# A change to a kernel

A Trainium2 kernel in Tile. Each change is traced through the code before it is run; then its result is given, and at the end why.

## The inputs

From the reference program:

~~~python
D_MODEL = 1024
BATCH = 1
SEQ = 256
DEPTH = 1
N_HEADS = 8
HEAD_DIM = D_MODEL // N_HEADS
ATTN_WIDTH = N_HEADS * HEAD_DIM
CONV_WIDTH = D_MODEL
CONV_KERNEL = 31
MOBA_BLOCK = 256
MOBA_TOPK = 3
Q_CHUNK = 64
D_FF = -(-8 * D_MODEL // (3 * 256)) * 256
EPS = 1e-6
IN_SPLITS = (CONV_WIDTH, CONV_WIDTH, ATTN_WIDTH, ATTN_WIDTH, ATTN_WIDTH, D_MODEL, D_MODEL)
IN_WIDTH = sum(IN_SPLITS)
kernel_name = 'hybrid_conformer_conv_moba_swiglu'
_first_inputs = setup_inputs
_narrow_inputs = setup_inputs
_drawn_inputs = setup_inputs
def setup_inputs(seed: int = 0) -> dict:
    key = jax.random.key(seed)
    ks = jax.random.split(key, 20)
    f32 = jnp.float32
    def nrm(k, shape, fan_in):
        return jax.random.normal(k, shape, f32) * (fan_in ** -0.5)
    def gain(k, shape):
        return 1.0 + 0.01 * jax.random.normal(k, shape, f32)
    def bias(k, shape):
        return 0.01 * jax.random.normal(k, shape, f32)
    return {
        'x': jax.random.normal(ks[0], (BATCH, SEQ, D_MODEL), f32),
        'norm1_g': gain(ks[1], (DEPTH, D_MODEL)),
        'w_in': nrm(ks[2], (DEPTH, D_MODEL, IN_WIDTH), D_MODEL),
        'dw_w': nrm(ks[3], (DEPTH, CONV_KERNEL, CONV_WIDTH), CONV_KERNEL),
        'dw_b': bias(ks[4], (DEPTH, CONV_WIDTH)),
        'conv_ln_g': gain(ks[5], (DEPTH, CONV_WIDTH)),
        'conv_ln_b': bias(ks[6], (DEPTH, CONV_WIDTH)),
        'w_conv_out': nrm(ks[7], (DEPTH, CONV_WIDTH, D_MODEL), CONV_WIDTH),
        'q_norm_g': gain(ks[8], (DEPTH, HEAD_DIM)),
        'k_norm_g': gain(ks[9], (DEPTH, HEAD_DIM)),
        'w_attn_out': nrm(ks[10], (DEPTH, ATTN_WIDTH, D_MODEL), ATTN_WIDTH),
        'w_out': nrm(ks[11], (DEPTH, D_MODEL, D_MODEL), D_MODEL),
        'norm2_g': gain(ks[12], (DEPTH, D_MODEL)),
        'w_ffn_gate': nrm(ks[13], (DEPTH, D_MODEL, D_FF), D_MODEL),
        'w_ffn_up': nrm(ks[14], (DEPTH, D_MODEL, D_FF), D_MODEL),
        'w_ffn_down': nrm(ks[15], (DEPTH, D_FF, D_MODEL), D_FF),
    }
def setup_inputs(seed=0):
    import zlib
    import numpy as np
    out = dict(_first_inputs(seed))
    spreads = {}
    factors = {'norm1_g': 8.0,
     'dw_b': 7.615,
     'conv_ln_g': 8.0,
     'conv_ln_b': 8.0,
     'q_norm_g': 8.0,
     'k_norm_g': 8.0,
     'norm2_g': 8.0}
    for name, (base, spread) in spreads.items():
        noise = np.random.default_rng([zlib.crc32(name.encode()), seed]).standard_normal(out[name].shape)
        drawn = base * np.exp(spread * noise) if base else spread * noise
        out[name] = __import__('jax').numpy.asarray(drawn.astype(out[name].dtype))
    for name, factor in factors.items():
        out[name] = (out[name] * factor).astype(out[name].dtype)
    return out
def setup_inputs(seed=0):
    out = dict(_narrow_inputs(seed))
    wider = {'dw_b': 4.81, 'conv_ln_g': 7.59, 'conv_ln_b': 7.52, 'norm2_g': 4.64}
    for name, times in wider.items():
        mean = out[name].mean()
        out[name] = (mean + times * (out[name] - mean)).astype(out[name].dtype)
    return out
def setup_inputs(seed=0):
    import zlib
    import numpy as np
    out = dict(_drawn_inputs(seed))
    spreads = {}
    factors = {}
    for name, (base, spread) in spreads.items():
        noise = np.random.default_rng([zlib.crc32(name.encode()), seed]).standard_normal(out[name].shape)
        drawn = base * np.exp(spread * noise) if base else spread * noise
        out[name] = __import__('jax').numpy.asarray(drawn.astype(out[name].dtype))
    for name, factor in factors.items():
        out[name] = (out[name] * factor).astype(out[name].dtype)
    return out
~~~

## The kernel

This version passes the check below. Lines that stand in the diff are not repeated here, as marked.

~~~python
# ... lines 1 to 3 stand in the diff
from concourse import mybir
from concourse.masks import make_identity
# ... lines 6 to 11 stand in the diff
P = 128
D = 1024
S = 256
T = S // P
H = 8
KC = 31
FF = 2816
KD = D // P
KF = FF // P
CW = 512
G = 2
EPS = 1e-6
BIG = 1e30
N_DW = KD * KC
C_G1, C_DB, C_LG, C_LB, C_G2 = (N_DW + KD * i for i in range(5))
# ... lines 27 to 36 stand in the diff
    cst = ctx.enter_context(tc.tile_pool(name="cst", bufs=1))
    wp = ctx.enter_context(tc.tile_pool(name="wp", bufs=1))
    t8 = ctx.enter_context(tc.tile_pool(name="t8", bufs=2))
    sm = ctx.enter_context(tc.tile_pool(name="sm", bufs=2))
# ... lines 41 to 121 stand in the diff
                       allow_small_or_imprecise_dtypes=True)
# ... lines 123 to 348 stand in the diff
    from concourse.bass_utils import run_bass_kernel_spmd
    def cols(w):
        k, n = w.shape
        return w.reshape(k // (G * P), G, P, n // CW, CW).transpose(3, 0, 2, 1, 4)
    def vec(v):
        return v.reshape(-1, P).T
    i = {name: np.asarray(a) for name, a in inputs.items()}
    x = i["x"].reshape(S, D)
    gate, up = i["w_ffn_gate"][0], i["w_ffn_up"][0]
    gu = np.stack([gate.reshape(D, FF // 256, 256), up.reshape(D, FF // 256, 256)], axis=2).reshape(D, 2 * FF)
# ... lines 359 to 369 stand in the diff
        "w_gu": cols(gu),
        "w_dn": cols(i["w_ffn_down"][0]),
    }
    nc = bacc.Bacc("TRN2", target_bir_lowering=False, num_devices=1)
    feed, args = {}, []
    for name, a in arrays.items():
        a = np.ascontiguousarray(a)
        feed[f"in_{name}"] = a
        args.append(nc.dram_tensor(f"in_{name}", a.shape, mybir.dt.from_np(a.dtype), kind="ExternalInput").ap())
    o = nc.dram_tensor("out_0", (S, D), F32, kind="ExternalOutput").ap()
    with tile.TileContext(nc) as tc:
        hybrid_block(tc, *args, o)
    r = run_bass_kernel_spmd(nc, [feed], core_ids=[0])
    return r.results[0]["out_0"].reshape(1, S, D)
~~~

## The check

Each version is built for the chip and then run in the instruction-level simulator with its race detector on. The run must end, and the outputs must be finite and agree with the reference within bounds. A version can fail by a data race, a semaphore race, a deadlock, NaN or inf, wrong values, a read of memory that it has not written, or a refusal by the build. The simulator fills memory that was never written with NaN and refuses most reads of bytes that still belong to an earlier tile. Tile gives a tile its slot at its first write; tiles of one tag take their slots in the order in which the code first writes them, while other ready work may be reordered; a deadlock over slots is found when the kernel is built.

## Change 1, to the kernel above

~~~diff
--- before.py
+++ after.py
@@ -1,3 +1,4 @@
+from collections import defaultdict
 from contextlib import ExitStack
 import concourse.bass as bass
 import concourse.tile as tile
@@ -6,6 +7,7 @@
 from concourse._compat import with_exitstack
 F32 = mybir.dt.float32
 F32R = mybir.dt.float32r
+BF16 = mybir.dt.bfloat16
 AF = mybir.ActivationFunctionType
 ALU = mybir.AluOpType
 PSUM = bass.MemoryType.PSUM
@@ -27,10 +29,16 @@
 C_QG = N_DW + 5 * KD
 C_KG = C_QG + 1
 N_PAR = C_KG + 1
-RAW_BUFS = 6
-SPL_BUFS = 7
-DMA_AHEAD = 12
-SPLIT_AHEAD = 6
+RAW_BUFS = 5
+SPL_BUFS = 8
+AHEAD = 6
+TAPS = 5
+HEAD_STEP = 3
+WARM = 8
+class Chunk:
+    def __init__(self, name, w, lhs, nk, done):
+        self.name, self.w, self.lhs, self.nk, self.done = name, w, lhs, nk, done
+        self.acc = None
 @with_exitstack
 def hybrid_block(ctx: ExitStack, tc: tile.TileContext, x, xT, par, w_in, w_co, w_ao, w_o, w_gu, w_dn, out):
     nc = tc.nc
@@ -41,81 +49,63 @@
     ps = ctx.enter_context(tc.tile_pool(name="ps", bufs=1, space=PSUM))
     early = ctx.enter_context(ExitStack())
     ea = early.enter_context(tc.tile_pool(name="ea", bufs=1))
-    pieces = []
-    for w, order, nk in (
-        (w_in, (2, 0, 3, 1, 4, 6, 8, 5, 7, 9, 10, 11, 12, 13), KD),
-        (w_ao, (0, 1), KD),
-        (w_co, (0, 1), KD),
-        (w_o, (0, 1), KD),
-        (w_gu, range(FF // 256), KD),
-        (w_dn, (0, 1), KF),
-    ):
-        for c in order:
-            pieces += [w[c, g] for g in range(nk // G)]
+    ctx.enter_context(tc.manual_schedule())
+    def bank(name, *shape):
+        return ps.tile([P, *shape], F32, tag="tr", bufs=4, name=name)
+    slots = []
+    jobs, late = defaultdict(list), defaultdict(list)
+    def add(*chunks):
+        n = chunks[0].nk // G
+        parts = [range(n)] if len(chunks) == 1 else [range(n // 2), range(n // 2, n)]
+        for part in parts:
+            for c in chunks:
+                slots.extend((c, g) for g in part)
     raw, hi, lo = {}, {}, {}
-    at = {"dma": 0, "split": 0, "use": 0}
+    at = {"dma": 0, "split": 0}
     def stream_dma(upto):
-        while at["dma"] < min(upto, len(pieces)):
+        while at["dma"] < min(upto, len(slots)):
             i = at["dma"]
+            c, g = slots[i]
             raw[i] = wp.tile([P, G, CW], F32, tag="raw", bufs=RAW_BUFS, name=f"raw{i}")
-            nc.sync.dma_start(raw[i], pieces[i])
+            nc.sync.dma_start(raw[i], c.w[g])
             at["dma"] += 1
     def stream_split(upto):
-        while at["split"] < min(upto, len(pieces)):
+        while at["split"] < min(upto, len(slots)):
             i = at["split"]
-            stream_dma(i + 1)
             hi[i] = wp.tile([P, G, CW], F32R, tag="whi", bufs=SPL_BUFS, name=f"whi{i}")
             lo[i] = wp.tile([P, G, CW], F32R, tag="wlo", bufs=SPL_BUFS, name=f"wlo{i}")
             r = raw.pop(i)
             nc.scalar.copy(hi[i], r)
             nc.vector.tensor_sub(lo[i], r, hi[i].bitcast(F32))
             at["split"] += 1
-    side = []
-    def drain(n):
-        for _ in range(min(n, len(side))):
-            side.pop(0)()
-    def chunk(lhs, nk, per_piece=0, t_outer=False):
-        xh, xl = lhs
-        acc = [ps.tile([P, CW], F32, tag="mm", bufs=4, name=f"mm{at['use']}_{t}") for t in range(T)]
-        n = nk // G
-        first = at["use"]
-        mine = []
-        for g in range(n):
-            i = first + g
-            stream_dma(i + DMA_AHEAD)
-            stream_split(i + SPLIT_AHEAD)
-            if not t_outer:
-                for j in range(G):
-                    k = g * G + j
-                    for t in range(T):
-                        mm(acc[t], xh, xl, i, j, k, t, nk)
-                hi.pop(i), lo.pop(i)
-            drain(per_piece)
-        at["use"] += n
-        return acc
-    def mm(a, xh, xl, i, j, k, t, nk):
-        tok = slice(t * P, (t + 1) * P)
-        nc.tensor.matmul(a, xh[:, k, tok], hi[i][:, j, :], start=(k == 0), stop=False)
-        nc.tensor.matmul(a, xh[:, k, tok], lo[i][:, j, :], start=False, stop=False)
-        nc.tensor.matmul(a, xl[:, k, tok], hi[i][:, j, :], start=False, stop=(k == nk - 1))
     def pair(name):
         return (
             t8.tile([P, KD, S], F32R, tag="t8h", name=name + "h"),
             t8.tile([P, KD, S], F32R, tag="t8l", name=name + "l"),
         )
+    def mm3(c, i, g, t):
+        xh, xl = c.lhs()
+        tok = slice(t * P, (t + 1) * P)
+        for j in range(G):
+            k = g * G + j
+            nc.tensor.matmul(c.acc[t], xh[:, k, tok], hi[i][:, j, :], start=(k == 0), stop=False)
+            nc.tensor.matmul(c.acc[t], xh[:, k, tok], lo[i][:, j, :], start=False, stop=False)
+            nc.tensor.matmul(c.acc[t], xl[:, k, tok], hi[i][:, j, :], start=False, stop=(k == c.nk - 1))
     prm = cst.tile([P, N_PAR], F32, name="prm")
     nc.scalar.dma_start(prm, par)
     xt = ea.tile([P, KD, S], F32, tag="vs", name="xt")
-    nc.sync.dma_start(xt[:, 0:2, :], xT[:, 0:2, :])
-    stream_dma(1)
-    nc.sync.dma_start(xt[:, 2:8, :], xT[:, 2:8, :])
-    stream_dma(5)
     xs = cst.tile([P, T, D], F32, name="xs")
-    nc.scalar.dma_start(xs, x.rearrange("(t p) d -> p t d", p=P))
+    warm = cst.tile([P, CW], BF16, name="warm")
+    nc.vector.memset(warm, 0.0)
+    wps = bank("wps", CW)
+    for _ in range(WARM):
+        nc.tensor.matmul(wps, warm[:, :P], warm, start=True, stop=True)
     ident = cst.tile([P, P], F32, name="ident")
     make_identity(nc, ident)
     mhalf = cst.tile([P, 8], F32, name="mhalf")
     nc.gpsimd.memset(mhalf, -0.5)
+    aT = ea.tile([P, KD, KC - 1 + S], F32, tag="aT", name="aT")
+    nc.gpsimd.memset(aT[:, :, : KC - 1], 0.0)
     dist = cst.tile([P, 3, P], F32, name="dist")
     for b, base in ((0, 0), (1, -P), (2, 0)):
         nc.gpsimd.iota(dist[:, b, :], pattern=[[1, P]], base=base, channel_multiplier=-1,
@@ -123,226 +113,373 @@
     for b in (0, 2):
         nc.gpsimd.affine_select(out=dist[:, b, :], in_=dist[:, b, :], compare_op=ALU.is_ge, fill=-BIG,
                                 base=0, pattern=[[-1, P]], channel_multiplier=1)
-    aT = ea.tile([P, KD, KC - 1 + S], F32, tag="aT", name="aT")
-    nc.gpsimd.memset(aT[:, :, : KC - 1], 0.0)
-    gqs = cst.tile([P, 1], F32, name="gqs")
-    nc.vector.tensor_scalar_mul(gqs, prm[:, C_QG : C_QG + 1], float(P) ** -0.5)
     def rsqrt_mean(o, ss, n, width):
         nc.vector.tensor_scalar(o, ss, 1.0 / n, EPS, op0=ALU.mult, op1=ALU.add)
         nc.gpsimd.tensor_tensor(o, o, mhalf[:, :width], op=ALU.pow)
-    xg = pair("xg")
-    for k in range(KD):
-        g = prm[:, C_G1 + k : C_G1 + k + 1]
-        nc.scalar.activation(xg[0][:, k, :], xt[:, k, :], AF.Copy, scale=g)
-        nc.vector.scalar_tensor_tensor(xg[1][:, k, :], xt[:, k, :], g, xg[0][:, k, :].bitcast(F32),
-                                       op0=ALU.mult, op1=ALU.subtract)
-        if k == 1:
-            stream_split(2)
-    junk = wp.tile([P, D], F32, tag="junk", name="junk")
-    ss = sm.tile([P, T], F32, name="ss")
-    for t in range(T):
-        nc.scalar.activation(junk, xs[:, t, :], AF.Square, accum_out=ss[:, t : t + 1])
+    xg, aoT, yT, mT, hT = {}, {}, {}, {}, {}
     rstd = cst.tile([P, T], F32, name="rstd")
-    rsqrt_mean(rstd, ss, D, T)
+    rhalf = cst.tile([P, T], F32, name="rhalf")
+    rstd2 = cst.tile([P, T], F32, name="rstd2")
+    gqs = cst.tile([P, 1], F32, name="gqs")
     def r1(t):
         return rstd[:, t : t + 1]
-    cacc = ea.tile([P, KD, S], F32, tag="cacc", name="cacc")
+    cacc = {}
+    yt = {}
+    bst = sm.tile([P, T, 4, 6], F32, bufs=1, name="bst")
+    mv = sm.tile([P, T, 2], F32, bufs=1, name="mv")
+    lr = sm.tile([P, T], F32, bufs=1, name="lr")
+    taps = []
     def conv_tap(j, k):
         w = prm[:, j * KC + k : j * KC + k + 1]
         src = aT[:, j, k : k + S]
+        if j not in cacc:
+            both = ea.tile([P, 2, S], F32, tag="cacc", bufs=2, name=f"cacc{j}")
+            cacc[j], cacc[j + 1] = both[:, 0, :], both[:, 1, :]
         if k == 0:
-            nc.vector.tensor_scalar(cacc[:, j, :], src, w, prm[:, C_DB + j : C_DB + j + 1],
+            nc.vector.tensor_scalar(cacc[j], src, w, prm[:, C_DB + j : C_DB + j + 1],
                                     op0=ALU.mult, op1=ALU.add)
         else:
-            nc.vector.scalar_tensor_tensor(cacc[:, j, :], src, w, cacc[:, j, :], op0=ALU.mult, op1=ALU.add)
-    def conv_block(b, gate, up):
+            nc.vector.scalar_tensor_tensor(cacc[j], src, w, cacc[j], op0=ALU.mult, op1=ALU.add)
+    def run_taps(slot, n):
+        for _ in range(min(n, len(taps))):
+            p, k, j = taps.pop(0)
+            conv_tap(2 * p + j, k)
+            if k == KC - 1 and j == 1:
+                jobs[slot + 1].append(lambda: norm_stats(p))
+                if p == KD // 2 - 1:
+                    late[slot + 1].append(norm_scale)
+                    jobs[slot + 2].append(lambda: norm_back(0))
+                    jobs[slot + 3].append(lambda: norm_back(1))
+    def conv_done(p):
+        def done(slot, acc):
+            a = {}
+            def gate():
+                for t in range(T):
+                    sg = sm.tile([P, 256], F32, tag="e0", name=f"csg{p}{t}")
+                    nc.scalar.activation(sg, acc[t][:, :256], AF.Sigmoid, scale=r1(t))
+                    a[t] = sm.tile([P, 256], F32, tag="e1", name=f"ca{p}{t}")
+                    nc.vector.scalar_tensor_tensor(a[t], acc[t][:, 256:], r1(t), sg, op0=ALU.mult, op1=ALU.mult)
+            def turn():
+                tr = bank(f"atr{p}", 2, S)
+                for j in range(2):
+                    for t in range(T):
+                        nc.tensor.transpose(tr[:, j, t * P : (t + 1) * P], a[t][:, j * P : (j + 1) * P], ident)
+                nc.scalar.copy(aT[:, 2 * p : 2 * p + 2, KC - 1 :], tr)
+                taps.extend((p, k, j) for k in range(KC) for j in range(2))
+            jobs[slot + 1].append(gate)
+            jobs[slot + 2].append(turn)
+        return done
+    def norm_stats(p):
+        if not yt:
+            yt[0] = ea.tile([P, T, D], F32, tag="yt", name="yt")
+        tr = bank(f"ytr{p}", T, 256)
         for t in range(T):
-            sg = sm.tile([P, CW], F32, tag="e0", name=f"csg{b}{t}")
-            nc.scalar.activation(sg, gate[t], AF.Sigmoid, scale=r1(t))
-            a = sm.tile([P, CW], F32, tag="e1", name=f"ca{b}{t}")
-            nc.vector.scalar_tensor_tensor(a, up[t], r1(t), sg, op0=ALU.mult, op1=ALU.mult)
-            tr = ps.tile([P, 4, P], F32, tag="tr", bufs=2, name=f"atr{b}{t}")
-            for j in range(4):
-                nc.tensor.transpose(tr[:, j, :], a[:, j * P : (j + 1) * P], ident)
-            o = KC - 1 + t * P
-            nc.scalar.copy(aT[:, 4 * b : 4 * b + 4, o : o + P], tr)
-        for j0 in (0, 2):
-            for k in range(KC):
-                for j in (j0, j0 + 1):
-                    side.append(lambda j=4 * b + j, k=k: conv_tap(j, k))
+            for j in range(2):
+                nc.tensor.transpose(tr[:, t, j * P : (j + 1) * P], cacc[2 * p + j][:, t * P : (t + 1) * P], ident)
+        nc.scalar.copy(yt[0][:, :, p * 256 : (p + 1) * 256], tr)
+        for t in range(T):
+            nc.vector.bn_stats(bst[:, t, p, :], tr[:, t, :])
+    def norm_scale():
+        for t in range(T):
+            nc.vector.bn_aggr(mv[:, t, :], bst[:, t])
+        nc.vector.tensor_scalar_add(lr, mv[:, :, 1], EPS)
+        nc.gpsimd.tensor_tensor(lr, lr, mhalf[:, :T], op=ALU.pow)
+        for t in range(T):
+            nc.vector.tensor_scalar(yt[0][:, t, :], yt[0][:, t, :], mv[:, t, 0:1], lr[:, t : t + 1],
+                                    op0=ALU.subtract, op1=ALU.mult)
+    def norm_back(half):
+        if not yT:
+            yT[0] = pair("y")
+        yh, yl = yT[0]
+        for k2 in (4 * half, 4 * half + 2):
+            tr = bank(f"yb{k2}", 2, S)
+            sl = sm.tile([P, 2, S], F32, tag="u", name=f"sl{k2}")
+            for j in range(2):
+                k = k2 + j
+                for t in range(T):
+                    nc.tensor.transpose(tr[:, j, t * P : (t + 1) * P], yt[0][:, t, k * P : (k + 1) * P], ident)
+                nc.scalar.activation(sl[:, j, :], tr[:, j, :], AF.Silu, bias=prm[:, C_LB + k : C_LB + k + 1],
+                                     scale=prm[:, C_LG + k : C_LG + k + 1])
+            nc.scalar.copy(yh[:, k2 : k2 + 2, :], sl)
+            nc.vector.tensor_sub(yl[:, k2 : k2 + 2, :], sl, yh[:, k2 : k2 + 2, :].bitcast(F32))
+    vs = {}
+    qk = {}
+    def normed(name, b):
+        def done(slot, acc):
+            st = {}
+            def squares():
+                sq = st["sq"] = sm.tile([P, T, 4], F32, tag="sq", name="sq")
+                for t in range(T):
+                    for h in range(4):
+                        junk = sm.tile([P, P], F32, tag="junk", name="junk")
+                        nc.scalar.activation(junk, acc[t][:, h * P : (h + 1) * P], AF.Square, scale=r1(t),
+                                             accum_out=sq[:, t, h : h + 1])
+            def root():
+                m = st["m"] = sm.tile([P, T, 4], F32, tag="m", name="m")
+                rsqrt_mean(m.rearrange("p t h -> p (t h)"), st["sq"].rearrange("p t h -> p (t h)"), P, 8)
+                for t in range(T):
+                    nc.vector.tensor_scalar_mul(m[:, t, :], m[:, t, :], r1(t))
+            def scale():
+                o = qk[name, b] = ea.tile([P, T, CW], F32, tag=name, name=f"{name}{b}")
+                for h in range(4):
+                    for t in range(T):
+                        nc.scalar.activation(o[:, t, h * P : (h + 1) * P], acc[t][:, h * P : (h + 1) * P], AF.Copy,
+                                             scale=st["m"][:, t, h : h + 1])
+            jobs[slot + 1].append(squares)
+            late[slot + 1].append(root)
+            jobs[slot + 2].append(scale)
+        return done
+    def v_done(b):
+        def done(slot, acc):
+            def evac():
+                if not vs:
+                    vs[0] = ea.tile([P, T, D], F32, tag="vs", name="vs")
+                for t in range(T):
+                    nc.scalar.activation(vs[0][:, t, b * CW : (b + 1) * CW], acc[t], AF.Copy, scale=r1(t))
+            jobs[slot + 1].append(evac)
+            for i in range(4):
+                head(slot + 1 + i, slot + 2 + HEAD_STEP * i, 4 * b + i)
+        return done
+    def head(first, slot, h):
+        hs = slice((h % 4) * P, (h % 4 + 1) * P)
+        vh = slice(h * P, (h + 1) * P)
+        halves = ((0, slice(0, 1)), (1, slice(1, 3)))
+        s = {}
+        def turn():
+            tq = bank(f"tq{h}", 4, P)
+            for i, n in enumerate("qk"):
+                for t in range(T):
+                    nc.tensor.transpose(tq[:, 2 * i + t, :], qk[n, h // 4][:, t, hs], ident)
+            s["q"] = sm.tile([P, S], F32, tag="qT", bufs=4, name=f"qT{h}")
+            s["k"] = sm.tile([P, S], F32, tag="kT", bufs=4, name=f"kT{h}")
+            nc.scalar.activation(s["q"], tq[:, 0:2, :], AF.Copy, scale=gqs)
+            nc.scalar.activation(s["k"], tq[:, 2:4, :], AF.Copy, scale=prm[:, C_KG : C_KG + 1])
+        def score():
+            s["bias"] = sm.tile([P, 3, P], F32, tag="bias", name=f"bias{h}")
+            nc.scalar.mul(s["bias"], dist, 2.0 ** (-8.0 * (h + 1) / H))
+            s["sc"] = bank(f"sc{h}", 4, P)
+            nc.tensor.matmul(s["sc"][:, 0, :], s["q"][:, :P], s["k"][:, :P], start=True, stop=True)
+            nc.tensor.matmul(s["sc"][:, 1:3, :], s["q"][:, P:], s["k"], start=True, stop=True)
+        def soft():
+            sx = s["bias"]
+            p = s["p"] = sm.tile([P, 3, P], F32, tag="p", name=f"p{h}")
+            nmx = sm.tile([P, T], F32, tag="nmx", name=f"nmx{h}")
+            den = sm.tile([P, T], F32, tag="den", name=f"den{h}")
+            for t, b in halves:
+                nc.vector.tensor_tensor_reduce(sx[:, b, :], s["sc"][:, b, :], s["bias"][:, b, :], scale=-1.0,
+                                               scalar=3.0e38, op0=ALU.add, op1=ALU.min, accum_out=nmx[:, t : t + 1])
+            for t, b in halves:
+                nc.scalar.activation(p[:, b, :], sx[:, b, :], AF.Exp, bias=nmx[:, t : t + 1], scale=-1.0,
+                                     accum_out=den[:, t : t + 1])
+            s["den"] = den
+        def divide():
+            nc.vector.reciprocal(s["den"], s["den"])
+            for t, b in halves:
+                nc.scalar.activation(s["p"][:, b, :], s["p"][:, b, :], AF.Copy, scale=s["den"][:, t : t + 1])
+        def turn_p():
+            tp = bank(f"tp{h}", 4, P)
+            for i in range(3):
+                nc.tensor.transpose(tp[:, i, :], s["p"][:, i, :], ident)
+            s["pT"] = sm.tile([P, 3, P], F32, tag="pT", name=f"pT{h}")
+            nc.scalar.copy(s["pT"], tp[:, 0:3, :])
+        def values():
+            if not aoT:
+                aoT[0] = pair("ao")
+            pv = bank(f"pv{h}", S)
+            nc.tensor.matmul(pv, vs[0][:, 0, vh], s["pT"][:, 0:2, :], start=True, stop=False)
+            nc.tensor.matmul(pv[:, P:], vs[0][:, 1, vh], s["pT"][:, 2, :], start=False, stop=True)
+            nc.scalar.copy(aoT[0][0][:, h, :], pv)
+            s["pv"] = pv
+        def rest():
+            nc.vector.tensor_sub(aoT[0][1][:, h, :], s["pv"], aoT[0][0][:, h, :].bitcast(F32))
+        jobs[first].append(turn)
+        jobs[slot].append(score)
+        late[slot].append(soft)
+        late[slot + 1].append(divide)
+        jobs[slot + 2].append(turn_p)
+        jobs[slot + 3].append(values)
+        late[slot + 3].append(rest)
+    sgs = ea.tile([P, 2, T, D], F32, tag="sgs", name="sgs")
+    mg = sgs[:, 1]
+    def gate_done(i, b):
+        def done(slot, acc):
+            def evac():
+                for t in range(T):
+                    nc.scalar.activation(sgs[:, i, t, b * CW : (b + 1) * CW], acc[t], AF.Tanh,
+                                         scale=rhalf[:, t : t + 1])
+            jobs[slot + 1].append(evac)
+        return done
+    def attn_done(b):
+        cols = slice(b * CW, (b + 1) * CW)
+        def done(slot, acc):
+            def evac():
+                for t in range(T):
+                    nc.vector.scalar_tensor_tensor(mg[:, t, cols], mg[:, t, cols], 1.0, acc[t],
+                                                   op0=ALU.add, op1=ALU.mult)
+            late[slot + 1].append(evac)
+        return done
+    def merge_done(b):
+        cols = slice(b * CW, (b + 1) * CW)
+        def done(slot, acc):
+            def evac():
+                for t in range(T):
+                    u = sm.tile([P, CW], F32, tag="u", name=f"u{b}{t}")
+                    nc.vector.scalar_tensor_tensor(u, sgs[:, 0, t, cols], 1.0, acc[t], op0=ALU.add, op1=ALU.mult)
+                    nc.vector.tensor_add(mg[:, t, cols], mg[:, t, cols], u)
+            def turn():
+                if not mT:
+                    mT[0] = pair("m")
+                mh, ml = mT[0]
+                for k2 in (4 * b, 4 * b + 2):
+                    tr = bank(f"mtr{k2}", 2, S)
+                    for j in range(2):
+                        for t in range(T):
+                            nc.tensor.transpose(tr[:, j, t * P : (t + 1) * P],
+                                                mg[:, t, (k2 + j) * P : (k2 + j + 1) * P], ident)
+                    nc.scalar.activation(mh[:, k2 : k2 + 2, :], tr, AF.Copy, scale=0.5)
+                    nc.vector.scalar_tensor_tensor(ml[:, k2 : k2 + 2, :], tr, 0.5, mh[:, k2 : k2 + 2, :].bitcast(F32),
+                                                   op0=ALU.mult, op1=ALU.subtract)
+            jobs[slot + 1].append(evac)
+            jobs[slot + 3].append(turn)
+        return done
+    s2 = sm.tile([P, T, 2], F32, bufs=1, name="s2")
+    def out_done(b):
+        cols = slice(b * CW, (b + 1) * CW)
+        def done(slot, acc):
+            def evac():
+                for t in range(T):
+                    nc.vector.tensor_add(xs[:, t, cols], xs[:, t, cols], acc[t])
+            def turn():
+                if not hT:
+                    hT[0] = pair("h")
+                hh, hl = hT[0]
+                for k2 in (4 * b, 4 * b + 2):
+                    tr = bank(f"htr{k2}", 2, S)
+                    for j in range(2):
+                        k = k2 + j
+                        g = prm[:, C_G2 + k : C_G2 + k + 1]
+                        for t in range(T):
+                            nc.tensor.transpose(tr[:, j, t * P : (t + 1) * P], xs[:, t, k * P : (k + 1) * P], ident)
+                        nc.scalar.activation(hh[:, k, :], tr[:, j, :], AF.Copy, scale=g)
+                        nc.vector.scalar_tensor_tensor(hl[:, k, :], tr[:, j, :], g, hh[:, k, :].bitcast(F32),
+                                                       op0=ALU.mult, op1=ALU.subtract)
+            def squares():
+                for t in range(T):
+                    junk = sm.tile([P, CW], F32, tag="u", name="junk2")
+                    nc.scalar.activation(junk, xs[:, t, cols], AF.Square, accum_out=s2[:, t, b : b + 1])
+                if b:
+                    nc.vector.tensor_add(rstd2, s2[:, :, 0], s2[:, :, 1])
+                    rsqrt_mean(rstd2, rstd2, D, T)
+            jobs[slot + 1].append(evac)
+            jobs[slot + 2].append(turn)
+            late[slot + 2].append(squares)
+        return done
+    ff = {}
+    def ffn_done(c):
+        def done(slot, acc):
+            f = {}
+            def gate():
+                for t in range(T):
+                    r = rstd2[:, t : t + 1]
+                    sg = sm.tile([P, 256], F32, tag="e0", name=f"fs{c}{t}")
+                    nc.scalar.activation(sg, acc[t][:, :256], AF.Silu, scale=r)
+                    f[t] = sm.tile([P, 256], F32, tag="e1", name=f"f{c}{t}")
+                    nc.vector.scalar_tensor_tensor(f[t], acc[t][:, 256:], r, sg, op0=ALU.mult, op1=ALU.mult)
+            def turn():
+                if not ff:
+                    early.close()
+                    late_pool = ctx.enter_context(tc.tile_pool(name="ff", bufs=1))
+                    ff[0] = (late_pool.tile([P, KF, S], F32R, name="fh"), late_pool.tile([P, KF, S], F32R, name="fl"))
+                fh, fl = ff[0]
+                k2 = slice(2 * c, 2 * c + 2)
+                tr = bank(f"ftr{c}", 2, S)
+                for j in range(2):
+                    for t in range(T):
+                        nc.tensor.transpose(tr[:, j, t * P : (t + 1) * P], f[t][:, j * P : (j + 1) * P], ident)
+                nc.scalar.copy(fh[:, k2, :], tr)
+                nc.vector.tensor_sub(fl[:, k2, :], tr, fh[:, k2, :].bitcast(F32))
+            jobs[slot + 1].append(gate)
+            jobs[slot + 2].append(turn)
+        return done
+    def store(b, t, acc, parts):
+        w = CW // parts
+        for i in range(parts):
+            cols = slice(b * CW + i * w, b * CW + (i + 1) * w)
+            o = sm.tile([P, w], F32, tag="u", name=f"o{b}{t}{i}")
+            nc.vector.tensor_add(o, acc[t][:, i * w : (i + 1) * w], xs[:, t, cols])
+            nc.sync.dma_start(out[t * P : (t + 1) * P, cols], o)
+    def down_done(b):
+        def done(slot, acc):
+            if b == 0:
+                late[slot + 1].append(lambda: [store(b, t, acc, 1) for t in range(T)])
+        return done
+    for p in range(KD // 2):
+        add(Chunk(f"conv{p}", w_in[p], lambda: xg[0], KD, conv_done(p)))
     for b in range(2):
-        gate = chunk(xg, KD, 4 if b else 0)
-        up = chunk(xg, KD, 4 if b else 0)
-        conv_block(b, gate, up)
-    vs = ea.tile([P, T, D], F32, tag="vs", name="vs")
-    aoT = pair("ao")
-    def normed(pt, name):
-        o = ea.tile([P, T, CW], F32, tag=name, name=name)
-        sq = sm.tile([P, T, 4], F32, tag="sq", name="sq")
-        for t in range(T):
-            for h in range(4):
-                nc.scalar.activation(junk[:, :P], pt[t][:, h * P : (h + 1) * P], AF.Square, scale=r1(t),
-                                     accum_out=sq[:, t, h : h + 1])
-        m = sm.tile([P, T, 4], F32, tag="m", name="m")
-        rsqrt_mean(m.rearrange("p t h -> p (t h)"), sq.rearrange("p t h -> p (t h)"), P, 8)
-        for t in range(T):
-            nc.vector.tensor_scalar_mul(m[:, t, :], m[:, t, :], r1(t))
-            nc.vector.tensor_tensor(o[:, t, :].rearrange("p (h d) -> p h d", h=4),
-                                    pt[t].rearrange("p (h d) -> p h d", h=4),
-                                    m[:, t, :, None].to_broadcast([P, 4, P]), op=ALU.mult)
-        return o
-    def head(h, qn, kn):
-        hs = slice((h % 4) * P, (h % 4 + 1) * P)
-        bias = sm.tile([P, 3, P], F32, tag="bias", name=f"bias{h}")
-        nc.scalar.mul(bias, dist, 2.0 ** (-8.0 * (h + 1) / H))
-        tq = ps.tile([P, 4, P], F32, tag="tr", bufs=2, name=f"tq{h}")
-        for i, src in enumerate((qn, kn)):
-            for t in range(T):
-                nc.tensor.transpose(tq[:, 2 * i + t, :], src[:, t, hs], ident)
-        qT = sm.tile([P, S], F32, tag="qT", name=f"qT{h}")
-        kT = sm.tile([P, S], F32, tag="kT", name=f"kT{h}")
-        nc.scalar.activation(qT, tq[:, 0:2, :], AF.Copy, scale=gqs)
-        nc.scalar.activation(kT, tq[:, 2:4, :], AF.Copy, scale=prm[:, C_KG : C_KG + 1])
-        sc = ps.tile([P, 4, P], F32, tag="at", bufs=2, name=f"sc{h}")
-        nc.tensor.matmul(sc[:, 0, :], qT[:, :P], kT[:, :P], start=True, stop=True)
-        nc.tensor.matmul(sc[:, 1:3, :], qT[:, P:], kT, start=True, stop=True)
-        s = sm.tile([P, 3, P], F32, tag="s", name=f"s{h}")
-        p = sm.tile([P, 3, P], F32, tag="p", name=f"p{h}")
-        nmx = sm.tile([P, T], F32, tag="nmx", name=f"nmx{h}")
-        den = sm.tile([P, T], F32, tag="den", name=f"den{h}")
-        for t, b in ((0, slice(0, 1)), (1, slice(1, 3))):
-            nc.vector.tensor_tensor_reduce(s[:, b, :], sc[:, b, :], bias[:, b, :], scale=-1.0, scalar=3.0e38,
-                                           op0=ALU.add, op1=ALU.min, accum_out=nmx[:, t : t + 1])
-            nc.scalar.activation(p[:, b, :], s[:, b, :], AF.Exp, bias=nmx[:, t : t + 1], scale=-1.0,
-                                 accum_out=den[:, t : t + 1])
-        nc.vector.reciprocal(den, den)
-        for t, b in ((0, slice(0, 1)), (1, slice(1, 3))):
-            nc.vector.tensor_scalar_mul(p[:, b, :], p[:, b, :], den[:, t : t + 1])
-        tp = ps.tile([P, 4, P], F32, tag="tr", bufs=2, name=f"tp{h}")
-        for i in range(3):
-            nc.tensor.transpose(tp[:, i, :], p[:, i, :], ident)
-        pT = sm.tile([P, 3, P], F32, tag="pT", name=f"pT{h}")
-        nc.scalar.copy(pT, tp[:, 0:3, :])
-        pv = ps.tile([P, S], F32, tag="at", bufs=2, name=f"pv{h}")
-        vh = slice(h * P, (h + 1) * P)
-        nc.tensor.matmul(pv, vs[:, 0, vh], pT[:, 0:2, :], start=True, stop=False)
-        nc.tensor.matmul(pv[:, P:], vs[:, 1, vh], pT[:, 2, :], start=False, stop=True)
-        nc.scalar.copy(aoT[0][:, h, :], pv)
-        nc.vector.tensor_sub(aoT[1][:, h, :], pv, aoT[0][:, h, :].bitcast(F32))
-    for b in range(2):
-        qn = normed(chunk(xg, KD, 5), "qn")
-        kn = normed(chunk(xg, KD, 5), "kn")
-        v = chunk(xg, KD, 5)
-        for t in range(T):
-            nc.scalar.activation(vs[:, t, b * CW : (b + 1) * CW], v[t], AF.Copy, scale=r1(t))
-        for h in range(4 * b, 4 * b + 4):
-            head(h, qn, kn)
-    sgs = ea.tile([P, 2, T, D], F32, tag="sgs", name="sgs")
+        add(Chunk(f"q{b}", w_in[4 + b], lambda: xg[0], KD, normed("q", b)))
+        add(Chunk(f"k{b}", w_in[6 + b], lambda: xg[0], KD, normed("k", b)))
+        add(Chunk(f"v{b}", w_in[8 + b], lambda: xg[0], KD, v_done(b)))
     for i in range(2):
         for b in range(2):
-            a = chunk(xg, KD, 5)
+            add(Chunk(f"g{i}{b}", w_in[10 + 2 * i + b], lambda: xg[0], KD, gate_done(i, b)))
+    for b in range(2):
+        add(Chunk(f"ao{b}", w_ao[b], lambda: aoT[0], KD, attn_done(b)))
+    add(*(Chunk(f"co{b}", w_co[b], lambda: yT[0], KD, merge_done(b)) for b in range(2)))
+    add(*(Chunk(f"wo{b}", w_o[b], lambda: mT[0], KD, out_done(b)) for b in range(2)))
+    ffn = [Chunk(f"gu{c}", w_gu[c], lambda: hT[0], KD, ffn_done(c)) for c in range(FF // 256)]
+    add(*ffn[:2])
+    for c in ffn[2:]:
+        add(c)
+    for b in range(2):
+        add(Chunk(f"dn{b}", w_dn[b], lambda: ff[0], KF, down_done(b)))
+    xg[0] = pair("xg")
+    for q in range(4):
+        nc.sync.dma_start(xt[:, 2 * q : 2 * q + 2, :], xT[:, 2 * q : 2 * q + 2, :])
+        stream_dma(q + 1)
+    nc.sync.dma_start(xs, x.rearrange("(t p) d -> p t d", p=P))
+    stream_dma(AHEAD)
+    for q in range(4):
+        for k in (2 * q, 2 * q + 1):
+            g = prm[:, C_G1 + k : C_G1 + k + 1]
+            nc.scalar.activation(xg[0][0][:, k, :], xt[:, k, :], AF.Copy, scale=g)
+            nc.vector.scalar_tensor_tensor(xg[0][1][:, k, :], xt[:, k, :], g, xg[0][0][:, k, :].bitcast(F32),
+                                           op0=ALU.mult, op1=ALU.subtract)
+        stream_split(q + 1)
+    def first_norm():
+        ss = sm.tile([P, T, 2], F32, bufs=1, name="ss")
+        for t in range(T):
+            for b in range(2):
+                junk = sm.tile([P, CW], F32, tag="u", name="junk1")
+                nc.scalar.activation(junk, xs[:, t, b * CW : (b + 1) * CW], AF.Square, accum_out=ss[:, t, b : b + 1])
+        nc.vector.tensor_add(rstd, ss[:, :, 0], ss[:, :, 1])
+        rsqrt_mean(rstd, rstd, D, T)
+        nc.vector.tensor_scalar_mul(rhalf, rstd, 0.5)
+        nc.vector.tensor_scalar_mul(gqs, prm[:, C_QG : C_QG + 1], float(P) ** -0.5)
+    late[1].append(first_norm)
+    n = len(slots)
+    tail = 3
+    for slot, (c, g) in enumerate(slots):
+        for job in jobs.pop(slot, ()):
+            job()
+        if g == 0:
+            c.acc = [ps.tile([P, CW], F32, tag="mm", bufs=4, name=f"{c.name}_{t}") for t in range(T)]
+        if slot < n - tail:
             for t in range(T):
-                nc.scalar.activation(sgs[:, i, t, b * CW : (b + 1) * CW], a[t], AF.Sigmoid, scale=r1(t))
-    mg = sgs[:, 1]
-    for b in range(2):
-        a = chunk(aoT, KD, 5)
-        cols = slice(b * CW, (b + 1) * CW)
-        for t in range(T):
-            nc.vector.tensor_mul(mg[:, t, cols], a[t], mg[:, t, cols])
-    drain(len(side))
-    yt = ea.tile([P, T, D], F32, tag="vs", name="yt")
-    mv = sm.tile([P, T, 2], F32, name="mv")
-    lr = sm.tile([P, T], F32, name="lr")
-    for t in range(T):
-        st = sm.tile([P, 2, 6], F32, tag="st", name=f"st{t}")
-        for b in range(2):
-            tr = ps.tile([P, 4, P], F32, tag="tr", bufs=2, name=f"ytr{b}{t}")
-            for j in range(4):
-                nc.tensor.transpose(tr[:, j, :], cacc[:, 4 * b + j, t * P : (t + 1) * P], ident)
-            cols = slice(b * CW, (b + 1) * CW)
-            nc.scalar.copy(yt[:, t, cols], tr.rearrange("p j c -> p (j c)"))
-            nc.vector.bn_stats(st[:, b, :], tr.rearrange("p j c -> p (j c)"))
-        nc.vector.bn_aggr(mv[:, t, :], st)
-        rsqrt_mean(lr[:, t : t + 1], mv[:, t, 1:2], 1, 1)
-        nc.vector.tensor_scalar(yt[:, t, :], yt[:, t, :], mv[:, t, 0:1], lr[:, t : t + 1],
-                                op0=ALU.subtract, op1=ALU.mult)
-    yT = pair("y")
-    for k2 in range(0, KD, 2):
-        tr = ps.tile([P, 2, S], F32, tag="tr", bufs=2, name=f"yb{k2}")
-        sl = sm.tile([P, 2, S], F32, tag="e0", name=f"sl{k2}")
-        for j in range(2):
-            k = k2 + j
+                mm3(c, slot, g, t)
+        elif slot == n - 1:
             for t in range(T):
-                nc.tensor.transpose(tr[:, j, t * P : (t + 1) * P], yt[:, t, k * P : (k + 1) * P], ident)
-            nc.scalar.activation(sl[:, j, :], tr[:, j, :], AF.Silu, bias=prm[:, C_LB + k : C_LB + k + 1],
-                                 scale=prm[:, C_LG + k : C_LG + k + 1])
-        nc.vector.tensor_copy(yT[0][:, k2 : k2 + 2, :], sl)
-        nc.vector.tensor_sub(yT[1][:, k2 : k2 + 2, :], sl, yT[0][:, k2 : k2 + 2, :].bitcast(F32))
-    mT = None
-    for b in range(2):
-        a = chunk(yT, KD)
-        if mT is None:
-            mT = pair("m")
-        cols = slice(b * CW, (b + 1) * CW)
-        for t in range(T):
-            u = sm.tile([P, CW], F32, tag="e1", name=f"u{b}{t}")
-            nc.vector.tensor_mul(u, a[t], sgs[:, 0, t, cols])
-            nc.vector.tensor_add(mg[:, t, cols], mg[:, t, cols], u)
-        for k2 in range(4 * b, 4 * b + 4, 2):
-            tr = ps.tile([P, 2, S], F32, tag="tr", bufs=2, name=f"mtr{k2}")
-            for j in range(2):
-                for t in range(T):
-                    nc.tensor.transpose(tr[:, j, t * P : (t + 1) * P], mg[:, t, (k2 + j) * P : (k2 + j + 1) * P],
-                                        ident)
-            nc.scalar.copy(mT[0][:, k2 : k2 + 2, :], tr)
-            nc.vector.tensor_sub(mT[1][:, k2 : k2 + 2, :], tr, mT[0][:, k2 : k2 + 2, :].bitcast(F32))
-    hT = None
-    s2 = sm.tile([P, T, 2], F32, name="s2")
-    for b in range(2):
-        a = chunk(mT, KD)
-        if hT is None:
-            hT = pair("h")
-        cols = slice(b * CW, (b + 1) * CW)
-        for t in range(T):
-            nc.vector.tensor_add(xs[:, t, cols], xs[:, t, cols], a[t])
-        for k in range(4 * b, 4 * b + 4):
-            g = prm[:, C_G2 + k : C_G2 + k + 1]
-            tr = ps.tile([P, 2, P], F32, tag="tr", bufs=2, name=f"htr{k}")
-            for t in range(T):
-                nc.tensor.transpose(tr[:, t, :], xs[:, t, k * P : (k + 1) * P], ident)
-            trf = tr.rearrange("p t c -> p (t c)")
-            nc.scalar.activation(hT[0][:, k, :], trf, AF.Copy, scale=g)
-            nc.vector.scalar_tensor_tensor(hT[1][:, k, :], trf, g, hT[0][:, k, :].bitcast(F32),
-                                           op0=ALU.mult, op1=ALU.subtract)
-        for t in range(T):
-            nc.scalar.activation(junk[:, :CW], xs[:, t, cols], AF.Square, accum_out=s2[:, t, b : b + 1])
-    rstd2 = cst.tile([P, T], F32, name="rstd2")
-    nc.vector.tensor_add(rstd2, s2[:, :, 0], s2[:, :, 1])
-    rsqrt_mean(rstd2, rstd2, D, T)
-    early.close()
-    late = ctx.enter_context(tc.tile_pool(name="late", bufs=1))
-    fh = late.tile([P, KF, S], F32R, name="fh")
-    fl = late.tile([P, KF, S], F32R, name="fl")
-    for c in range(FF // 256):
-        a = chunk(hT, KD)
-        tr = ps.tile([P, 2, S], F32, tag="tr", bufs=2, name=f"ftr{c}")
-        for t in range(T):
-            r = rstd2[:, t : t + 1]
-            sg = sm.tile([P, 256], F32, tag="e0", name=f"fs{c}{t}")
-            nc.scalar.activation(sg, a[t][:, :256], AF.Silu, scale=r)
-            f = sm.tile([P, 256], F32, tag="e1", name=f"f{c}{t}")
-            nc.vector.scalar_tensor_tensor(f, a[t][:, 256:], r, sg, op0=ALU.mult, op1=ALU.mult)
-            for j in range(2):
-                nc.tensor.transpose(tr[:, j, t * P : (t + 1) * P], f[:, j * P : (j + 1) * P], ident)
-        nc.scalar.copy(fh[:, 2 * c : 2 * c + 2, :], tr)
-        nc.vector.tensor_sub(fl[:, 2 * c : 2 * c + 2, :], tr, fh[:, 2 * c : 2 * c + 2, :].bitcast(F32))
-    for b in range(2):
-        a = chunk((fh, fl), KF)
-        cols = slice(b * CW, (b + 1) * CW)
-        for t in range(T):
-            o = sm.tile([P, CW], F32, tag="e1", name=f"o{b}{t}")
-            nc.vector.tensor_add(o, a[t], xs[:, t, cols])
-            nc.sync.dma_start(out[t * P : (t + 1) * P, cols], o)
+                for i in range(tail):
+                    mm3(c, n - tail + i, g - tail + 1 + i, t)
+                store(1, t, c.acc, 2)
+        stream_dma(slot + AHEAD + RAW_BUFS)
+        stream_split(slot + AHEAD)
+        run_taps(slot, TAPS - 3)
+        for job in late.pop(slot, ()):
+            job()
+        run_taps(slot, 3)
+        if g == c.nk // G - 1:
+            c.done(slot, c.acc)
+    assert not taps and not jobs and not late
 def kernel(**inputs):
     import numpy as np
     import concourse.bacc as bacc
@@ -359,11 +496,15 @@
     dw = i["dw_w"][0].reshape(KC, KD, P).transpose(2, 1, 0).reshape(P, N_DW)
     par = np.concatenate([dw] + [vec(i[n][0]) for n in (
         "norm1_g", "dw_b", "conv_ln_g", "conv_ln_b", "norm2_g", "q_norm_g", "k_norm_g")], axis=1)
+    w_in = i["w_in"][0]
+    cu, cg = (w_in[:, j * D : (j + 1) * D].reshape(D, KD // 2, 256) for j in range(2))
+    conv = np.stack([cg, cu], axis=2).reshape(D, 2 * D)
+    w_in = np.concatenate([conv, w_in[:, 2 * D :]], axis=1)
     arrays = {
         "x": x,
         "xT": x.T.reshape(KD, P, S).transpose(1, 0, 2),
         "par": par,
-        "w_in": cols(i["w_in"][0]),
+        "w_in": cols(w_in),
         "w_co": cols(i["w_conv_out"][0]),
         "w_ao": cols(i["w_attn_out"][0]),
         "w_o": cols(i["w_out"][0]),
~~~

### Trace

1. The diff, hunk by hunk.
- Imports: `defaultdict`, `BF16`. Constants: `RAW_BUFS` 5, `SPL_BUFS` 8, `AHEAD` 6, `TAPS` 5, class `Chunk`.
- Stream: `pieces` becomes `slots` of (chunk, g). `raw`, `whi` and `wlo` tags keep 4096-byte tiles. `manual_schedule` is entered. PSUM tags are now `tr` (4) and `mm` (4).
- Prologue: bf16 `warm`, eight warm-up matmuls into `wps`, and `aT` memset moved earlier.
- Convolution: `cacc` is now two-column-block tiles with bufs=2; a `taps` queue is drained by `run_taps`; `norm_stats`, `norm_scale` and `norm_back` are deferred through `jobs` and `late`.
- Attention: `normed`, `v_done` and `head` are split into staged closures; `qT`/`kT` bufs=4.
- Gates, merge, output, FFN, store: the same staging, with sigmoid replaced by tanh and factors of one half.
- Main loop: jobs, matmuls, stream, taps, late jobs, done. The host reorders the conv columns of `w_in`.

2. PSUM count. `bank` tiles are at most 2 KiB each, 4 of `tr` plus 4 of `mm`, which makes 8 banks. Each `mm` tile is [128, 512] fp32, one bank. This equals the 8 banks that the Trainium skill's PSUM page gives.

3. SBUF total, in bytes per partition, small tiles rounded to 32.
- `ea`: vs 8192, aT 8·286·4 = 9152, cacc 2·2048 = 4096, yt 8192, q 4096, k 4096, sgs 16384. Sum 54208.
- `cst`: prm 1184, xs 8192, warm 1024, ident 512, mhalf 32, dist 1536, four small 128. Sum 12608.
- `wp`: (5+8+8)·4096 = 86016. `t8`: 4·8192 = 32768.
- `sm`: e0 2048, e1 2048, u 4096, junk 1024, qT 4096, kT 4096, bias, p and pT 9216, small ones 576. Sum 27200.
- Total 212800. The SBUF page gives about 208 KiB, leaving next to nothing. It fits on this sum. The later `ff` pool needs 2·22528 = 45056, below the 54208 that `early.close()` frees.

4. Slot numbering. conv0 to conv3 take slots 0–15, q0 16–19, k0 20–23, v0 24–27, q1/k1/v1 28–39, gates 40–55, ao 56–63, co 64–71, wo 72–79. `c.done` runs at the end of a chunk's last slot. For conv0 that is slot 3, so `gate` runs in slot 4 and `turn` in slot 5. The turns of conv1, 2 and 3 run in slots 9, 13 and 17.

5. Tap numbering. `taps.extend((p, k, j) for k in range(KC) for j in range(2))` adds 62 per pair, 248 in all. Each slot pops `run_taps(slot, TAPS - 3)` = 2 and then `run_taps(slot, 3)`. Tap i therefore runs in slot 5 + i//5. By slot 17 all 248 are queued and only 65 are popped, so the queue does not run dry before the end.

6. Question: which `p` does `jobs[slot + 1].append(lambda: norm_stats(p))` use? `p` is a local of `run_taps`, rebound by `p, k, j = taps.pop(0)` on each trip. The lambda has no default argument, so it reads the value left when that call of `run_taps` ended.
- Pair 0: its last tap is index 61 = 12·5 + 1, slot 17, second of the two-tap call. Nothing is popped after it in that call, so `p` stays 0 and slot 18 runs `norm_stats(0)`, correctly.
- Pair 1: its last tap is index 123 = 24·5 + 3, slot 29. The three-tap call pops 122, 123, 124. Tap 124 is (2, 0, 0), so `p` ends as 2 and slot 30 runs `norm_stats(2)`.
- Pair 2: index 185 = 37·5, slot 42, first of the two-tap call; tap 186 rebinds `p` to 3. Slot 43 runs `norm_stats(3)`.
- Pair 3: index 247 is the last, slot 54; `min(n, len(taps))` ends the loop and `p` stays 3.

7. Following slot 30. Tap 124 called `conv_tap(4, 0)`, which created the `both` tile for `cacc[4]` and `cacc[5]` and wrote only `both[:, 0, :]`. Jobs run before taps, so at the start of slot 30 `cacc[5]` has no write: its first is tap 125, later in slot 30. `norm_stats(2)` issues `nc.tensor.transpose(tr[:, t, ...], cacc[2 * p + j][:, ...], ident)` for j = 1, reading that half. With bufs=2 the tile takes the place of pair 0's tile, whose data still lies in those bytes. No writer precedes the read in program order, so no dependency can delay it.

8. Consequences after that. `norm_stats(1)` never runs, so `yt[:, :, 256:512]` and `bst[:, :, 1, :]` are never written, yet `norm_scale` and `bn_aggr` read them. The first bad access remains the transpose in slot 30.

9. Could a slot cycle stop the build first? Pair 2's `cacc` waits for the slot-18 transposes, issued earlier. Pair 3's waits for pair 1's taps, done in slot 29. `vs` shares its tag with `xt`, read only in the prologue; `yt` has its own tag. `t8` goes xg, ao, y, m, h: ao starts in slot 32, y in slot 56 after the last xg matmul in slot 55, m in slot 72 after ao's last in slot 63, h in slot 79 after y's last in slot 71. Each waits only on earlier work.

10. Could a value or refusal arise earlier? `first_norm` in `late[1]` writes `rstd` and `gqs` before slot 4's `gate`. The host stacks `[cg, cu]` per 256 columns, matching `acc[t][:, :256]` as the sigmoid input. `warm` is memset before its matmuls. Tanh with `rhalf`, then `+1` and a final 0.5, gives the sigmoid. The accumulate in `values` opens with start over all S columns and adds onto the second half. Nothing fails here.

11. Weighing. The late-bound `p` is fixed by Python arithmetic, hence certain on every schedule. It first shows as a TensorE read of the unwritten half of pair 2's `cacc` tile, in bytes left by pair 0; unwritten `yt` and `bst` come later. The version is expected to fail by reading memory it has not written.

Verdict before the run: it reads memory that it has not written, or goes out of bounds (chance of passing: 3 in 100).

### Result

The version read memory that it had not written, or went out of bounds.

~~~text
RuntimeError: Attempt to read data for sbuf tensor bst_113 (id: 18) accessed memory that's partially uninitialized
~~~

## Trying a fix

Step 6 found this fault: the late-bound `p` in `run_taps`. The message's `bst_113` is the `bst` of step 8, only partly written because `norm_stats(1)` never ran. The repair must give each deferred call its own pair number, fixed where it is appended.

~~~diff
--- before.py
+++ after.py
@@ -146,5 +146,5 @@
             conv_tap(2 * p + j, k)
             if k == KC - 1 and j == 1:
-                jobs[slot + 1].append(lambda: norm_stats(p))
+                jobs[slot + 1].append(lambda p=p: norm_stats(p))
                 if p == KD // 2 - 1:
                     late[slot + 1].append(norm_scale)
~~~

The default argument fixes the pair, so `norm_stats` runs for 0, 1, 2 and 3 in slots 18, 30, 43 and 55. All of `bst` and `yt` is then written before `norm_scale` late in slot 55. Pair 3's `cacc` tile, first written in slot 42, follows pair 1's transposes in slot 30. No tile is added. What remains is a fault in the later merge or feed-forward stages that the first one hid, or the narrow margin of SBUF. Chance of passing: 90 in 100.

The patched version passed the check.

The pass confirms that the space fits, that no slot cycle forms, and that the later merge and feed-forward stages, which the first run never vouched for, keep within bounds. It does not confirm silicon, since the patched version was not run on a chip. The patch cures the fault, adds no order beyond what the statistics need, and gives up nothing of the change. No other printed closure shows the slip.

## Why change 1 failed

The rule comes from Python: a lambda looks up a local of its enclosing call when it runs, not when it is appended, and `taps.pop(0)` rebinds that local later in the same `run_taps` call. Before the change the deferred taps carried their values as defaults, `side.append(lambda j=4 * b + j, k=k: conv_tap(j, k))`, and the statistics ran inline in their loop after `drain(len(side))`.

A chip would be harmed too (not run): columns 256 to 511 of `yt` are never filled and the mean and variance take in stray bytes.

The trace in hindsight. The verdict before the run was right, and by the real cause. Step 6 decided it, and the recount confirms its calls of `norm_stats` with 0, 2, 3, 3. Step 8 also named the unwritten `bst[:, :, 1, :]` and its reader.

The weighing in step 11 did not hold: "It first shows as a TensorE read of the unwritten half of pair 2's `cacc` tile". The run was stopped on `bst`, not on `cacc`. The premature read in slot 30 is in the code, but it was not what got reported.

The sums of step 3 (212800 bytes, against about 208 KiB) and the slots of step 9 recount correctly. The first run already showed that the build accepted the space and found no slot cycle. The patched version's pass bears out the cure, and step 10's finding that the rearranged arithmetic gives the right values.

To carry over. When a change defers work in closures queued inside a loop, check whether each captured name is rebound before the closure runs, and count which calls result; then look for the block of a shared tile, here `bst`, that no call writes.
